# A change to a kernel

A Trainium2 kernel in raw Bass. Each change is traced through the code before it is run; then its result is given, and at the end why.

## The inputs

From the reference program:

~~~python
D_MODEL = 1024
BATCH = 1
SEQ = 512
DEPTH = 2
HEAD_DIM = 64
N_HEADS = D_MODEL // HEAD_DIM
N_SB_HEADS = N_HEADS // 2
N_DIL_HEADS = N_HEADS - N_SB_HEADS
N_FOX_HEADS = N_HEADS
D_ATTN = N_HEADS * HEAD_DIM
D_FF = -(-8 * D_MODEL // (3 * 256)) * 256
ROPE_THETA = 500000.0
ROT_DIM = HEAD_DIM // 4
Q_BLOCK = 128
DIL_PATTERNS = ((128, 1), (512, 4), (2048, 16))
RMS_EPS = 1e-5
N_EVEN = (DEPTH + 1) // 2
N_ODD = DEPTH // 2
kernel_name = "hybrid_stickbreak_dilated_fox_trunk"
_drawn_inputs = setup_inputs
def setup_inputs(seed: int = 0) -> dict:
    key = jax.random.key(seed)
    ks = jax.random.split(key, 12)
    f32 = jnp.float32
    res_scale = (2.0 * DEPTH) ** -0.5
    x = jax.random.normal(ks[0], (BATCH, SEQ, D_MODEL), f32)
    norm_mix = 1.0 + 0.02 * jax.random.normal(ks[1], (DEPTH, D_MODEL), f32)
    w_qkv_even = jax.random.normal(ks[2], (N_EVEN, D_MODEL, 3 * D_ATTN), f32) * D_MODEL ** -0.5
    w_o_even = jax.random.normal(ks[3], (N_EVEN, D_ATTN, D_MODEL), f32) * (D_ATTN ** -0.5 * res_scale)
    w_qkvf_odd = jax.random.normal(ks[4], (N_ODD, D_MODEL, 3 * D_ATTN + N_FOX_HEADS), f32) * D_MODEL ** -0.5
    b_forget = jax.random.uniform(ks[5], (N_ODD, N_FOX_HEADS), f32, minval=1.0, maxval=4.0)
    w_o_odd = jax.random.normal(ks[6], (N_ODD, D_ATTN, D_MODEL), f32) * (D_ATTN ** -0.5 * res_scale)
    norm_ffn = 1.0 + 0.02 * jax.random.normal(ks[7], (DEPTH, D_MODEL), f32)
    w_ffn_in = jax.random.normal(ks[8], (DEPTH, D_MODEL, 2 * D_FF), f32) * D_MODEL ** -0.5
    w_ffn_out = jax.random.normal(ks[9], (DEPTH, D_FF, D_MODEL), f32) * (D_FF ** -0.5 * res_scale)
    norm_final = 1.0 + 0.02 * jax.random.normal(ks[10], (D_MODEL,), f32)
    return {"x": x, "norm_mix": norm_mix, "w_qkv_even": w_qkv_even, "w_o_even": w_o_even,
            "w_qkvf_odd": w_qkvf_odd, "b_forget": b_forget, "w_o_odd": w_o_odd,
            "norm_ffn": norm_ffn, "w_ffn_in": w_ffn_in, "w_ffn_out": w_ffn_out,
            "norm_final": norm_final}
def setup_inputs(seed=0):
    import zlib
    import numpy as np
    out = dict(_drawn_inputs(seed))
    spreads = {}
    factors = {'norm_mix': 6.966, 'norm_ffn': 4.958, 'norm_final': 2.922}
    for name, (base, spread) in spreads.items():
        noise = np.random.default_rng([zlib.crc32(name.encode()), seed]).standard_normal(out[name].shape)
        drawn = base * np.exp(spread * noise) if base else spread * noise
        out[name] = __import__('jax').numpy.asarray(drawn.astype(out[name].dtype))
    for name, factor in factors.items():
        out[name] = (out[name] * factor).astype(out[name].dtype)
    return out
~~~

## The kernel

This version passes the check below. Parts that the changes do not touch are left out, as marked.

~~~python
from contextlib import ExitStack
import numpy as np
import concourse.bass as bass
from concourse import mybir
F32 = mybir.dt.float32
F32R = mybir.dt.float32r
BF16 = mybir.dt.bfloat16
ALU = mybir.AluOpType
ACT = mybir.ActivationFunctionType
AX = mybir.AxisListType.X
P = 128
D, T, DH, DFF, DEPTH = 1024, 512, 64, 2816, 2
NB = D // P
NT = T // P
NF = DFF // P
NPAIR = D // (2 * DH)
HEADS = 2 * NPAIR
STICK = NPAIR // 2
SCALE = DH ** -0.5
EPS = 1e-5
THETA = 500000.0
ROT = DH // 4
CONSTS = 7
MASKED = -1e30
POOL_OUT = 2
JOB = 8 * P
KW = [T - b * P for b in range(NT)]
KO = [sum(KW[:b]) for b in range(NT)]
# ... lines 29 to 31 left out
PACK = {4 * P: (0, 0), 3 * P: (1, 0), P: (1, 3 * P), 2 * P: (2, 0)}
KR, QR = (2, 3, 1, 0), (1, 0, 2, 3)
SIGNALS, DONE, PASSED = 3, (1, 2, 2, 3), (1, 3, 3, 4)
JV, JQK, JO, JIN, NOUT = 8, 2 * NPAIR, NB, 2 * NF, 3
# ... lines 36 to 40 left out
def loop(eng, start, end, body):
    if end - start == 1:
        body(start)
    elif end > start:
        with eng.Fori(start, end) as i:
            body(i)
def blk(i):
    return bass.ds(i, 1)
def trunk(nc, xt_d, gains_d, wa0_d, wa1_d, wf_d, win_d, wout_d, bf_d, rope_d, mult_d, masks_d, out_d):
    ctx = ExitStack()
    with ctx:
# ... lines 52 to 55 left out
        def sem(name):
            return ctx.enter_context(nc.semaphore(name))
# ... lines 58 to 68 left out
            assert used[0] <= NF * T
            return f_hi[:, a:a + n], f_lo[:, a:a + n]
        o_hi, o_lo = (v.rearrange("p (c t) -> p c t", c=NB) for v in parts(NB * T))
        pt = [parts(TRI) for _ in range(2)]
# ... lines 73 to 78 stand in the diff
        tmp = sb("tmp", [P, T])
        tmp2 = sb("tmp2", [P, T])
        tmp3 = sb("tmp3", [P, T])
        col_tmp = sb("col_tmp", [P, NT])
# ... lines 83 to 95 left out
        bforget = sb("bforget", [HEADS, 1])
# ... lines 97 to 100 left out
        f_rows = nc.dram_tensor("f_rows", (2, 4, HEADS, T), F32).ap()
        masks32 = v32[:, 0, :]
        zb = [[bank(f"zb{e}{b}") for b in range(3)] for e in range(2)]
        pb = bank("pb")
        ob = bank("ob")
        sums, col_sums = ob, zb[1][2]
# ... lines 107 to 111 left out
        def zt(e, w):
            b, at = PACK[w]
            return zb[e][b][:, at:at + w]
        x_loaded = [sem(f"x_loaded{i}") for i in range(4)]
        gains_loaded, const_loaded, const_ready, ones_ready = (sem(n) for n in ("gains_loaded", "const_loaded", "const_ready", "ones_ready"))
        w_loaded = [sem("w_loaded0"), sem("w_loaded1")]
        w_hi_ready, w_lo_ready, job_done = sem("w_hi_ready"), sem("w_lo_ready"), sem("job_done")
        h_hi_ready, h_lo_ready, x_new = sem("h_hi_ready"), sem("h_lo_ready"), sem("x_new")
        sq_ready, ssq_ready, ssq_summed, ln_done, rms_ready = (sem(n) for n in ("sq_ready", "ssq_ready", "ssq_summed", "ln_done", "rms_ready"))
        v_ready = sem("v_ready")
        qk_scaled, qk_hi_ready, qk_lo_ready, qk_dup_ready = (sem(n) for n in ("qk_scaled", "qk_hi_ready", "qk_lo_ready", "qk_dup_ready"))
        vs_hi_ready, vs_ready = sem("vs_hi_ready"), sem("vs_ready")
        z_ready, abs_ready, exp_done, ln_ready = (sem(n) for n in ("z_ready", "abs_ready", "exp_done", "ln_ready"))
        sp_ready, sp_hi_ready, sp_lo_ready = sem("sp_ready"), sem("sp_hi_ready"), sem("sp_lo_ready")
# ... lines 126 to 131 stand in the diff
        fg_step, fg_act, rows_stored, rows_loaded = (sem(n) for n in ("fg_step", "fg_act", "rows_stored", "rows_loaded"))
        eps_ready, col_ready, rms_raw, newton = sem("eps_ready"), sem("col_ready"), sem("rms_raw"), sem("newton")
        rows_clear, pool_out_ready = sem("rows_clear"), sem("pool_out_ready")
        rope_shuffled, rope_sin, mv2_clear = sem("rope_shuffled"), sem("rope_sin"), sem("mv2_clear")
# ... lines 136 to 141 stand in the diff
        def gate_cols(w):
            return w[:, g_job % 2, :].rearrange("p (c n) -> p c n", c=NB)[:, :, 0:HEADS]
        tmp_r = [v[0:HEADS, :] for v in (sp_hi[:, 0:T], sp_hi[:, T:2 * T], sp_lo[:, 0:T], sp_lo[:, T:2 * T], pt[1][0][:, 0:T])]
        block = ctx.enter_context(nc.Block())
# ... lines 146 to 150 left out
            return JOB0[L] + JATT[L]
        def ffn_out_job(L):
            return ffn_job(L) + JIN
        def own(e):
            return slice(DH * e, DH * (e + 1))
        def other(e):
            return own(1 - e)
        def is_st(kind, i):
            return (i % 2 == 1) == (kind == "stick")
        def pieces(eng, f_hi_part, f_lo_part, f_dup, L, kind, jn, which):
            def tiles(i):
                e = i // 2
                return e, (tmp, tmp2)[i % 2], (st if is_st(kind, i) else mv)[e]
            if f_hi_part:
                for i in which:
                    e, t, to = tiles(i)
                    eng.wait_ge(qk_scaled, jn * 2 + (L * HEADS + 1 + i % 2))
                    if not isinstance(jn, int) or jn > 0:
                        eng.wait_ge(z_ready, jn * (2 * SIGNALS) + (L * HEADS + e - 1) * SIGNALS)
                    f_hi_part(to[own(e), :], t[own(e), :]).then_inc(qk_hi_ready, 1)
            if f_lo_part:
                for i in which:
                    e, t, hi = tiles(i)
                    eng.wait_ge(qk_hi_ready, jn * 4 + (4 * L * NPAIR + i + 1))
                    out = st[e][other(e), :] if is_st(kind, i) else mv2[e][own(e), :]
                    f_lo_part(out, t[own(e), :], hi[own(e), :].bitcast(F32)).then_inc(qk_lo_ready, 1)
            if f_dup:
                for i in which:
                    e, t, hi = tiles(i)
                    if not is_st(kind, i) or kind == "fox":
                        eng.wait_ge(qk_hi_ready, jn * 4 + (4 * L * NPAIR + i + 1))
                        out = st2[e][own(e), :] if is_st(kind, i) else mv[e][other(e), :]
                        f_dup(out, hi[own(e), :].bitcast(F32)).then_inc(qk_dup_ready, 1)
        @block.sync
        def _(sp):
            def load(n0, di, half, src, width=JOB):
# ... lines 187 to 190 left out
                sp.dma_start(w_raw[:, s, 0:width], src).then_inc(w_loaded[s], 16)
            def loads(n0, count, dram, first):
                def two(i):
                    for e in range(2):
                        load(n0 + e, i * 2, i, dram[blk(i * 2 + (first + e))].rearrange("o p n -> p (o n)"))
                loop(sp, 0, count // 2, two)
# ... lines 197 to 206 left out
            def f_load(j):
                for e in range(2):
                    for ab, rows in enumerate((st2[e], mv2[e])):
                        sp.dma_start(rows[DH * (1 - e):DH * (1 - e) + 4, :].bitcast(F32),
                                     f_rows[ab][:, blk(j * 2 + e), :].rearrange("r o t -> r (o t)")).then_inc(rows_loaded, 16)
            for L in range(DEPTH):
# ... lines 213 to 216 left out
                else:
# ... lines 218 to 223 left out
                    one, hi, lo, nhi, nlo = (tmp_r[i] for i in range(5))
                    for ab, rows in enumerate(((one, one, hi, lo), (nhi, nlo, one, one))):
                        for r, src in enumerate(rows):
                            sp.dma_start(f_rows[ab, r], src.bitcast(F32)).then_inc(rows_stored, 16)
# ... lines 228 to 233 left out
                    def pair(j):
                        for e in range(2):
                            r = JV + 5 + e
                            load(n + 1 + r, j * 2, j, wa[blk(j * 2 + r)].rearrange("o p n -> p (o n)"))
                        sp.wait_ge(z_ready, j * (2 * SIGNALS) + (HEADS + 2) * SIGNALS)
                        f_load(j + 1)
                    loop(sp, 0, NPAIR - 1, pair)
# ... lines 241 to 252 left out
            for m in (0, 1, 2, NB - 2, 3, 4, 5, NB - 1):
# ... lines 254 to 257 left out
                sp.dma_start(out_d[:, m, :], v32[:].rearrange("p a b -> p (a b)")[:, m * T:(m + 1) * T]).then_inc(out_stored, 16)
            sp.wait_ge(out_stored, 16 * NB)
        @block.tensor
        def _(pe):
            mm = nc.tensor.matmul
# ... lines 263 to 265 left out
            def product(out, s, chunks, hi, lo, start=True, stop=True, wait=None, at=0, ends=True):
                for c, k in enumerate(chunks, at):
# ... lines 268 to 270 left out
                    mm(out, wh, hi[:, k, :], start=start and c == at, stop=False)
                    mm(out, wh, lo[:, k, :], start=False, stop=False)
                    last = mm(out, wl, hi[:, k, :], start=False, stop=stop and c == at + len(chunks) - 1)
                if ends:
                    last.then_inc(job_done, 1)
# ... lines 276 to 280 left out
            def sum_squares(stage, cols):
                pe.wait_ge(ssq_ready, (stage + 1) * NB)
                last = mm(sums[:], ones[:], ssq[:], start=True, stop=True)
                if cols:
                    for t in range(NT):
                        last = mm(col_sums[:, t:t + 1], ssq[:, t * P:(t + 1) * P], ones[:, 0:1], start=True, stop=True)
                last.then_inc(ssq_summed, 1)
# ... lines 288 to 293 left out
            def scores(kind, S, e):
                order = list(range(NT) if kind != "stick" else reversed(range(NT)))
                for b in order:
                    at, w, move = ((slice(b * P, (b + 1) * P), KW[b], slice(b * P, T)) if kind == "stick" else
                                   (slice(b * P, (b + 1) * P), QW[b], slice(0, QW[b])))
                    out = zt(e, w)
                    mm(out, st[e][:, at], mv[e][:, move], start=w != 3 * P, stop=False, skip_group_check=True)
                    mm(out, (st2 if kind == "fox" else st)[e][:, at], mv2[e][:, move], start=False, stop=False,
                       skip_group_check=True)
                for n, b in enumerate(order):
                    w = KW[b] if kind == "stick" else QW[b]
                    mask, at = ((m_strict[:], slice(0, P)) if kind == "stick" else
                                (m_dil[:, T - w:T], slice(0, w)) if kind == "dil" else (m_causal[:], slice(w - P, w)))
                    last = mm(zt(e, w)[:, at], ident_b[:], mask, start=False, stop=True, skip_group_check=True)
                    if n:
                        last.then_inc(z_ready, 1)
            def suffix_sums(S, e):
                pe.wait_ge(sp_hi_ready, S * NT + NT)
                pe.wait_ge(sp_lo_ready, S * NT + NT)
                for b in reversed(range(NT)):
                    out = zt(e, KW[b])
                    for later in range(b + 1, NT):
                        for v in (sp_hi, sp_lo):
                            mm(out[:, (later - b) * P:KW[b]], neg_one, v[:, KO[later]:KO[later] + KW[later]],
                               start=False, stop=False, skip_group_check=True)
                    for v in (sp_hi, sp_lo):
                        last = mm(out, neg_tri, v[:, KO[b]:KO[b] + KW[b]],
                                  start=False, stop=v is sp_lo, skip_group_check=True)
                    if b < NT - 1:
                        last.then_inc(second_ready, 1)
            def transposes(S, e):
                pe.wait_ge(rows_ready, (S - 2 * STICK) * NT + NT)
                for b in range(NT):
                    for k in reversed(range(b + 1)):
                        last = nc.tensor.transpose(zt(e, KW[k])[:, (b - k) * P:(b - k + 1) * P],
                                                   s32[e][:, QO[b] + k * P:QO[b] + (k + 1) * P], ident[:])
                        if b == NT - 1 and k in (2, 0):
                            last.then_inc(second_ready, 2 - k // 2)
            def second(kind, S, e):
                (suffix_sums if kind == "stick" else transposes)(S, e)
            def values(S, kind, e):
                hi, lo = pt[e]
                for n, b in enumerate(KR):
                    X = S if kind == "stick" else S - 2 * STICK
# ... lines 338 to 347 stand in the diff
                    pe.wait_ge(o_lo_ready, L * HEADS + 2 * k + 2)
                job = out_job(L) + n
                job_ready(job, 0)
                product(outs[n][:], job % 2, blocks, o_hi, o_lo, start=blocks[0] == 0, stop=blocks[-1] == NB - 1, wait=wait,
                        at=blocks[0], ends=blocks[-1] == NB - 1)
            def pair(L, kind, j, before=None, projects=2, first=False, fill=(), ropes=False):
                for e in range(2):
                    S = j * 2 + (L * HEADS + e)
                    pe.wait_ge(qk_lo_ready, j * 4 + (4 * L * NPAIR + 2 * e + 2))
                    pe.wait_ge(qk_dup_ready, j * 4 + (2 * NPAIR + 2 * e + 2) if kind == "fox" else j * 2 + (e + 1))
                    if e == 0 and kind == "fox":
                        pe.wait_ge(rows_loaded, j * 64 + 64)
                    if not first:
                        read(before, S - 2)
                    scores(kind, S, e)
                    if not (first and e == 0):
                        second(before if e == 0 else kind, S - 1, 1 - e)
                    if e < projects:
# ... lines 366 to 369 left out
                        else:
                            pe.wait_ge(qk_scaled, j * 2 + (L * HEADS + 3 + e))
                        product(pb[:], n0 % 2, range(NB), h_hi, h_lo)
                    elif fill:
                        if fill[0][0] == 0:
                            pe.wait_ge(qk_scaled, (L + 1) * HEADS)
# ... lines 376 to 383 stand in the diff
            pe.wait_ge(ones_ready, 1)
            for L in range(DEPTH):
                stage = 2 * L
                n = JOB0[L] + L
# ... lines 388 to 391 left out
                for half in range(2):
                    for c2 in range(4):
# ... lines 394 to 396 left out
                        for c in range(2):
# ... lines 398 to 401 left out
                            for t in range(NT):
                                out, tt = vb[half][t][:], slice(t * P, (t + 1) * P)
# ... lines 404 to 407 left out
                                mm(out, h_hi[:, k, tt], wh, start=k == 0, stop=False)
                                mm(out, h_hi[:, k, tt], wl, start=False, stop=False)
                                last = mm(out, h_lo[:, k, tt], wh, start=False, stop=k == NB - 1)
                        last.then_inc(job_done, 1)
# ... lines 412 to 420 left out
                if L == 0:
# ... lines 422 to 424 left out
                    loop(pe, 1, STICK - 1, lambda j: pair(0, "stick", j, "stick"))
                    pair(0, "stick", STICK - 1, "stick", ropes=True)
                    pair(0, "dil", STICK, "stick", ropes=True)
                    loop(pe, STICK + 1, NPAIR - 2, lambda j: pair(0, "dil", j, "dil", ropes=True))
                    pair(0, "dil", NPAIR - 2, "dil", projects=1, fill=FILL[0], ropes=True)
                    pair(0, "dil", NPAIR - 1, "dil", projects=0, fill=FILL[1])
                else:
                    pair(1, "fox", 0, first=True)
                    loop(pe, 1, NPAIR - 2, lambda j: pair(1, "fox", j, "fox"))
                    pair(1, "fox", NPAIR - 2, "fox", projects=1, fill=FILL[0])
                    pair(1, "fox", NPAIR - 1, "fox", projects=0, fill=FILL[1])
                S = (L + 1) * HEADS
                read("fox", S - 2)
# ... lines 438 to 446 stand in the diff
                def added(stage, i, e):
                    pe.wait_ge(x_new, i * 2 + ((stage - 1) * NB + e - 1))
                nj = out_job(L)
                def out_tiles(i):
                    for e in range(2):
                        added(stage + 1, i, e)
                        job_ready(nj + e, i * 2)
                        product(outs[e][:], (nj + e) % 2, range(NB), o_hi, o_lo)
                loop(pe, 1, NB // 2, out_tiles)
# ... lines 456 to 469 left out
                loop(pe, 1, NF // 2, in_tiles)
# ... lines 471 to 486 left out
                loop(pe, 1, NB // 2, ffn_tiles)
            sum_squares(2 * DEPTH, False)
        @block.scalar
        def _(act):
            f = nc.scalar.activation
            def alone():
                nc.scalar.nop(nofuse=True)
            def split(n0, di=0, half=0, width=JOB, view=None):
# ... lines 495 to 499 left out
                f(view(w_hi), view(w_raw), ACT.Copy).then_inc(w_hi_ready, 1)
            def squares(stage, m, e, first=False):
                if not first:
                    act.wait_ge(ssq_ready, m + (stage * NB - 1))
                    alone()
                f((tmp, tmp2)[e][:], x[:, m if isinstance(m, slice) else blk(m), :], ACT.Square).then_inc(sq_ready, 1)
            def gained(stage, m, e):
                g = gains[:, stage, blk(m)]
                if stage < 2 * DEPTH:
                    f(h_hi[:, blk(m), :], x[:, blk(m), :], ACT.Copy, scale=g).then_inc(h_hi_ready, 1)
                else:
                    f(y32[:, blk(m), :], x[:, blk(m), :], ACT.Copy, scale=g).then_inc(h_hi_ready, 1)
            def inverse_rms(stage, cols, lns):
                act.wait_ge(ssq_summed, stage + 1)
                f(rms[:], sums[:], ACT.Ln, bias=eps[:], scale=1.0 / D).then_inc(ln_done, 1)
                if cols:
                    f(rms_col[:], col_sums[:, 0:NT], ACT.Ln, bias=eps[:], scale=1.0 / D).then_inc(ln_done, 1)
                    act.wait_ge(ln_done, lns + 2)
# ... lines 518 to 528 stand in the diff
                    c = slice(KO[b], KO[b] + KW[b])
                    if kind == "stick":
                        f(s32[e][:, c], zt(e, KW[b]), ACT.Exp).then_inc(stick_exp, 1)
                    else:
                        f(pt[e][0][:, c], zt(e, KW[b]), ACT.Copy).then_inc(pt_hi_ready, 1)
            def hi_part(to, x):
                return f(to, x, ACT.Copy)
            def pair(L, kind, j, before=None, splits=True):
                for e in range(2):
# ... lines 538 to 552 stand in the diff
                        X = S - 2 * STICK
                        for n, b in enumerate(QR):
                            act.wait_ge(max_ready, X * NT + PASSED[n])
                            sums = {"accum_out": rsum[:, b:b + 1]} if kind == "fox" else {}
                            f(buf[:, QO[b]:QO[b] + QW[b]], zt(e, QW[b]), ACT.Exp,
                              bias=nmax[:, b:b + 1], **sums).then_inc(rows_exp, 1)
                    if splits and kind != "stick":
                        pieces(act, hi_part, None, None, L, kind, j + 1, range(1, 4) if e else range(1))
                    if splits and kind == "stick":
                        split(first_qk_job(L) + 4 + e, j * 2, j)
                    if kind == "dil":
                        for n, b in enumerate(QR):
                            act.wait_ge(rows_inv, X * NT + (n + 1))
                            c = slice(QO[b], QO[b] + QW[b])
                            f(buf[:, c], buf[:, c], ACT.Copy, scale=rinv[:, b:b + 1]).then_inc(rows_ready, 1)
                    if kind == "stick":
                        for n, b in enumerate(KR):
                            act.wait_ge(abs_ready, S * NT + (n + 1))
                            c = slice(KO[b], KO[b] + KW[b])
                            f(buf[:, c], buf[:, c], ACT.Exp, scale=-1.0).then_inc(exp_done, 1)
                        for n, b in enumerate(KR):
                            act.wait_ge(exp_done, S * NT + (n + 1))
                            c = slice(KO[b], KO[b] + KW[b])
# ... lines 576 to 587 left out
            for dst, a, b in ((m_dil[:], 0, T), (m_causal[:], T, T + P), (m_strict[:], T + P, T + 2 * P),
                              (ident_b[:], T + 2 * P, T + 3 * P), (ident[:], T + 2 * P, T + 3 * P), (neg_tri, T + 3 * P, D)):
                f(dst, masks32[:, a:b], ACT.Copy).then_inc(const_ready, 1)
            f(neg_one, ones[:], ACT.Copy, scale=-1.0).then_inc(const_ready, 1)
            for L in range(DEPTH):
# ... lines 593 to 595 left out
                if L == 1:
# ... lines 597 to 605 left out
                    f(tmp_r[0], fg_one, ACT.Copy).then_inc(fg_act, 1)
                    act.wait_ge(fg_step, 7)
                    f(tmp_r[3], tmp_r[1].bitcast(F32), ACT.Copy, scale=-1.0).then_inc(fg_act, 1)
                    f(tmp_r[4], tmp_r[2].bitcast(F32), ACT.Copy, scale=-1.0).then_inc(fg_act, 1)
                for c in range(1 + L, JV):
# ... lines 611 to 616 left out
                    if c == 4:
                        act.wait_ge(col_ready, L + 1)
                        act.wait_ge(job_done, n + 4)
                        for t in range(NT):
                            f(v32[:, t, 0:T], vb[0][t][:], ACT.Copy, scale=rms_col[:, t:t + 1]).then_inc(v_ready, 1)
                act.wait_ge(job_done, n + JV)
                for t in range(NT):
                    f(v32[:, t, T:D], vb[1][t][:], ACT.Copy, scale=rms_col[:, t:t + 1]).then_inc(v_ready, 1)
# ... lines 625 to 627 left out
                if L == 0:
                    pair(0, "stick", 0)
                    loop(act, 1, STICK, lambda j: pair(0, "stick", j, "stick"))
                    pair(0, "dil", STICK, "stick")
                    loop(act, STICK + 1, NPAIR - 1, lambda j: pair(0, "dil", j, "dil"))
                    pair(0, "dil", NPAIR - 1, "dil", splits=False)
                else:
                    pair(1, "fox", 0)
                    loop(act, 1, NPAIR - 1, lambda j: pair(1, "fox", j, "fox"))
# ... lines 637 to 643 stand in the diff
                    if stage == 2 * DEPTH:
                        squares(stage, m, e)
                    gained(stage, m, e)
                    if stage < 2 * DEPTH:
# ... lines 648 to 653 left out
                loop(act, 0, NB // 2, out_tiles)
                nj = ffn_job(L)
                def in_tile(i, first=False):
# ... lines 657 to 667 left out
                    alone()
                    f(f_hi[:].rearrange("p (c t) -> p c t", c=NF)[:, blk(i), :], tmp[:], ACT.Copy).then_inc(f_hi_ready, 1)
                in_tile(0, first=True)
                loop(act, 1, NF, in_tile)
                nj = ffn_out_job(L)
                def ffn_tiles(i, last=False):
                    for e in range(2):
                        for c in range(NOUT):
                            k = NOUT * e + c + 1
                            if last and L == DEPTH - 1 and k == 2 * NOUT:
                                break
                            a, b = OUT_CHUNKS[k % NOUT]
                            if last and k == 2 * NOUT:
# ... lines 681 to 684 left out
                loop(act, 0, NB // 2 - 1, ffn_tiles)
                ffn_tiles(NB // 2 - 1, last=True)
# ... lines 687 to 689 left out
        def _(dve):
            v = nc.vector
            def split(n0, di=0, width=JOB, view=None):
# ... lines 693 to 695 left out
                v.tensor_tensor(view(w_lo), view(w_raw), view(w_hi).bitcast(F32), ALU.subtract).then_inc(w_lo_ready, 1)
            def gained(stage, m):
                dve.wait_ge(h_hi_ready, m + (stage * NB + 1))
                v.scalar_tensor_tensor(h_lo[:, blk(m), :], x[:, blk(m), :], gains[:, stage, blk(m)],
                                       h_hi[:, blk(m), :].bitcast(F32), ALU.mult, ALU.subtract).then_inc(h_lo_ready, 1)
            def refine(stage, cols):
# ... lines 702 to 707 left out
                def steps(y, sums, t):
                    step(v.tensor_tensor(t, y, y, ALU.mult))
                    step(v.scalar_tensor_tensor(t, sums, D * EPS, t, ALU.add, ALU.mult))
                    step(v.tensor_scalar(t, t, -0.5 / D, 1.5, ALU.mult, ALU.add))
# ... lines 712 to 714 left out
                steps(rms[:], sums[:], tmp3[:]).then_inc(rms_ready, 1)
# ... lines 716 to 718 left out
            def scaled(L, kind, j, e, src=pb, alone=True):
                dve.wait_ge(job_done, j * 2 + (first_qk_job(L) + e + 1))
                sc, to = ((SCALE, tmp), (1.0, tmp2))[e]
                if kind == "dil":
                    r = (j - STICK) * 2 + e
                    v.scalar_tensor_tensor(to[:], src[:], sc, cosr[:], ALU.mult, ALU.mult)
                    v.stream_shuffle(tmp3[:], src[:], SWAP).then_inc(rope_shuffled, 1)
                    if alone:
                        dve.wait_ge(rope_shuffled, r + 1)
                        v.scalar_tensor_tensor(tmp3[:], tmp3[:], sc, sinr[:], ALU.mult, ALU.mult).then_inc(rope_sin, 1)
                        dve.wait_ge(rope_sin, r + 1)
                        v.tensor_tensor(to[:], to[:], tmp3[:], ALU.add).then_inc(qk_scaled, 1)
                else:
# ... lines 732 to 741 stand in the diff
                    hi, lo = pt[e]
                    if kind == "stick":
                        dve.wait_ge(stick_exp, S * NT + (n + 1))
                        v.tensor_copy(hi[:, c], s32[e][:, c]).then_inc(a_hi_ready, 1)
                    else:
                        dve.wait_ge(pt_hi_ready, (S - 2 * STICK) * NT + PASSED[n])
                        v.tensor_tensor(lo[:, c], zt(e, KW[b]), hi[:, c].bitcast(F32), ALU.subtract).then_inc(pt_lo_ready, 1)
            def pair(L, kind, j, next_kind, before=None, splits=True):
                for e in range(2):
                    S = j * 2 + (L * HEADS + e)
                    X = S - 2 * STICK
                    buf = s32[e]
                    if next_kind:
                        dve.wait_ge(qk_lo_ready, j * 4 + (4 * L * NPAIR + 4))
                        if next_kind == kind == "dil":
# ... lines 757 to 764 stand in the diff
                        for n, b in enumerate(QR):
                            dve.wait_ge(z_ready, S * SIGNALS + DONE[n])
                            v.tensor_reduce(nmax[:, b:b + 1], zt(e, QW[b]), AX, ALU.max, negate=True).then_inc(max_ready, 1)
                    if kind == "stick":
                        pieces(dve, v.tensor_copy, lo_part, v.tensor_copy, L, next_kind, j + 1, range(1, 4) if e else range(1))
                    if before or e == 1:
                        finish(before if e == 0 else kind, S - 1, 1 - e)
                    if kind != "stick" and next_kind:
                        pieces(dve, None, None, v.tensor_copy, L, next_kind, j + 1, range(1, 4) if e else range(1))
                    if splits and kind == "stick":
                        split(first_qk_job(L) + 4 + e, j * 2)
                    if kind == "stick":
                        if before or e == 1:
                            dve.wait_ge(second_ready, S * SIGNALS)
                        def high(n):
                            b = KR[n]
                            dve.wait_ge(sp_ready, S * NT + (n + 1))
                            c = slice(KO[b], KO[b] + KW[b])
                            v.tensor_copy(sp_hi[:, c], buf[:, c]).then_inc(sp_hi_ready, 1)
                        for n, b in enumerate(KR):
                            dve.wait_ge(ln_ready, S * NT + (n + 1))
                            c = slice(KO[b], KO[b] + KW[b])
                            v.scalar_tensor_tensor(buf[:, c], zt(e, KW[b]), 0.0, buf[:, c], ALU.max, ALU.add).then_inc(sp_ready, 1)
# ... lines 788 to 790 left out
                    else:
# ... lines 792 to 794 left out
                        def normalised(n):
                            b = QR[n]
                            dve.wait_ge(rows_inv, X * NT + (n + 1))
                            c = slice(QO[b], QO[b] + QW[b])
                            v.tensor_scalar(buf[:, c], buf[:, c], rinv[:, b:b + 1], None, ALU.mult).then_inc(rows_ready, 1)
                        for n, b in enumerate(QR):
                            dve.wait_ge(rows_exp, X * NT + (n + 1))
                            c = slice(QO[b], QO[b] + QW[b])
                            if kind == "dil":
# ... lines 804 to 812 left out
                        if kind == "dil":
# ... lines 814 to 818 left out
            for e in range(2):
                last = v.memset(mv2[e][other(e), :].bitcast(F32), 0.0)
            last.then_inc(mv2_clear, 1)
# ... lines 822 to 827 left out
            for L in range(DEPTH):
# ... lines 829 to 831 left out
                if L == 1:
# ... lines 833 to 837 left out
                    v.tensor_tensor(fg_z, logits[0:HEADS, :], rms[0:HEADS, :], ALU.mult).then_inc(fg_step, 1)
                    dve.wait_ge(fg_step, 1)
                    v.tensor_scalar(fg_z, fg_z, bforget[:], None, ALU.add).then_inc(fg_step, 1)
# ... lines 841 to 843 left out
                    v.scalar_tensor_tensor(fg_z, fg_z, 0.0, fg_soft, ALU.min, ALU.subtract).then_inc(fg_step, 1)
                    split(n + 2)
                    dve.wait_ge(fg_step, 4)
                    v.tensor_tensor_scan(fg_sum, fg_one, fg_z, 0.0, ALU.mult, ALU.add).then_inc(fg_step, 1)
# ... lines 848 to 850 left out
                    v.tensor_tensor(tmp_r[2], fg_sum, tmp_r[1].bitcast(F32), ALU.subtract).then_inc(fg_step, 1)
# ... lines 852 to 864 left out
                kind = ("stick", "fox")[L]
                split(fq + 1)
                scaled(L, kind, 0, 0, src=first_tiles[0])
                split(fq + 2)
                scaled(L, kind, 0, 1, src=first_tiles[1])
                pieces(dve, v.tensor_copy, lo_part, v.tensor_copy, L, kind, 0, range(4))
                split(fq + 3)
                if L == 0:
                    pair(0, "stick", 0, "stick")
                    loop(dve, 1, STICK - 1, lambda j: pair(0, "stick", j, "stick", "stick"))
                    pair(0, "stick", STICK - 1, "dil", "stick")
                    pair(0, "dil", STICK, "dil", "stick")
                    loop(dve, STICK + 1, NPAIR - 1, lambda j: pair(0, "dil", j, "dil", "dil"))
                    pair(0, "dil", NPAIR - 1, None, "dil", splits=False)
                else:
                    pair(1, "fox", 0, "fox")
                    loop(dve, 1, NPAIR - 1, lambda j: pair(1, "fox", j, "fox", "fox"))
# ... lines 882 to 888 stand in the diff
                    if between:
                        between()
                    if stage < 2 * DEPTH:
                        gained(stage, m)
# ... lines 893 to 899 left out
                loop(dve, 1, NB // 2, out_tiles)
                nj = ffn_job(L)
                def in_tile(i, e, first=False):
# ... lines 903 to 921 left out
                    v.tensor_tensor(f_lo[:].rearrange("p (c t) -> p c t", c=NF)[:, blk(i), :], tmp[:],
                                    f_hi[:].rearrange("p (c t) -> p c t", c=NF)[:, blk(i), :].bitcast(F32),
                                    ALU.subtract).then_inc(f_lo_ready, 1)
# ... lines 925 to 929 left out
                loop(dve, 1, NF // 2, in_tiles)
                nj = ffn_out_job(L)
                def ffn_tiles(i, last=False):
                    for e in range(2):
                        for c in range(NOUT):
                            k = NOUT * e + c + 1
                            if last and L == DEPTH - 1 and k == 2 * NOUT:
                                break
                            a, b = OUT_CHUNKS[k % NOUT]
                            if last and k == 2 * NOUT:
# ... lines 940 to 943 left out
                loop(dve, 0, NB // 2 - 1, ffn_tiles)
                ffn_tiles(NB // 2 - 1, last=True)
# ... lines 946 to 949 left out
        def _(pool):
            g = nc.gpsimd
            def squares(stage, m, e, first=False):
# ... lines 953 to 958 left out
                else:
                    pool.wait_ge(ssq_ready, m + stage * NB)
                    g.tensor_tensor(ssq[:], ssq[:], sq, ALU.add).then_inc(ssq_ready, 1)
            def stage_squares(stage):
# ... lines 963 to 966 left out
                loop(pool, 1, NB // 2, two)
            def low(S, e, ready, hi, lo, done):
                for n, b in enumerate(KR):
                    pool.wait_ge(ready, S * NT + (n + 1))
                    c = slice(KO[b], KO[b] + KW[b])
                    g.tensor_tensor(lo[:, c], s32[e][:, c], hi[:, c].bitcast(F32), ALU.subtract).then_inc(done, 1)
            def weights(S, e):
                low(S, e, a_hi_ready, *pt[e], a_lo_ready)
            def stick_pair(j, first=False):
                for e in range(2):
                    S = j * 2 + e
                    if not (first and e == 0):
                        weights(S - 1, 1 - e)
# ... lines 980 to 986 stand in the diff
                        pool.wait_ge(rope_shuffled, r + 1)
                        g.tensor_tensor(tmp3[:], tmp3[:], (sin_q, sinr[:])[e], ALU.mult).then_inc(rope_sin, 1)
                        pool.wait_ge(rope_sin, r + 1)
                        to = (tmp, tmp2)[e]
                        g.tensor_tensor(to[:], to[:], tmp3[:], ALU.add).then_inc(qk_scaled, 1)
                        pool.wait_ge(qk_scaled, j * 2 + (3 + e))
                    n0 = first_qk_job(L) + 4 + e
                    s = n0 % 2
                    pool.wait_ge(w_hi_ready, j * 2 + (n0 + 1))
# ... lines 996 to 1001 stand in the diff
                    for i in (range(1, 4) if e else range(1)):
                        if i:
                            pool.wait_ge(qk_lo_ready, j * 4 + (4 * L * NPAIR + 4 + i))
                        pieces(pool, None, lo_part, None, L, kind, j + 1, range(i, i + 1))
                    pool.wait_ge(qk_lo_ready, j * 4 + (4 * L * NPAIR + 5 + (3 if e else 0)))
            stage_squares(0)
            stick_pair(0, first=True)
            loop(pool, 1, STICK, stick_pair)
            pool.wait_ge(rope_ready, 3)
            softmax_pair(0, "dil", STICK, finish=True)
            loop(pool, STICK + 1, NPAIR - 1, lambda j: softmax_pair(0, "dil", j))
            for stage in range(1, 2 * DEPTH + 1):
                stage_squares(stage)
                if stage == 2:
                    pool.wait_ge(job_done, JOB0[1])
                    pool.wait_ge(ssq_ready, 3 * NB)
                    for side, rows in enumerate((st2[0], mv2[0], st2[1], mv2[1])):
                        if side == 2:
# ... lines 1020 to 1026 stand in the diff
def _tables():
    q = np.arange(P)[:, None]
    k = np.arange(T)[None, :] - (T - P)
    dist = q - k
    mult = ((dist >= 0) & (dist <= 128)).astype(np.float32)
    mult += (dist >= 0) & (dist % 4 == 0)
    mult += (dist >= 0) & (dist % 16 == 0)
    dil = np.where(mult > 0, 0.0, MASKED)
# ... lines 1035 to 1038 left out
    masks = np.concatenate([dil, causal, strict, np.eye(P), tri], 1).astype(np.float32)
# ... lines 1040 to 1045 left out
    for h in (0, DH):
# ... lines 1047 to 1057 left out
def kernel(x, norm_mix, w_qkv_even, w_o_even, w_qkvf_odd, b_forget, w_o_odd, norm_ffn, w_ffn_in, w_ffn_out, norm_final):
# ... lines 1059 to 1063 left out
    wf = a(w_qkvf_odd)[0][:, 3 * D:].reshape(NB, P, HEADS).transpose(1, 0, 2)
# ... lines 1065 to 1085 left out
~~~

## The check

Each version is built for the chip and then run in the instruction-level simulator with its race detector on. The run must end, and the outputs must be finite and agree with the reference within bounds. A version can fail by a data race, a semaphore race, a deadlock, NaN or inf, wrong values, a read of memory that it has not written, or a refusal by the build. The simulator fills memory that was never written with NaN and refuses most reads of bytes that still belong to an earlier tile. The race detector takes semaphore waits and drains, with what follows from them, as order. Queue order serves between TensorE's matmuls and transposes, except in the row-tile case below; on another engine it does not order a compute instruction's write after an earlier compute instruction's read, whatever the distance. It also counts as data races, when nothing orders them, two engines on one PSUM bank and 32-partition quadrant, reads included; two matmuls from different row tiles of one tiling mode into one bank and quadrant; and two Pool instructions in which different Q7 cores both read or both write the same 16 partitions, the cores being counted from each operand's start partition. A wait on an engine's compute instruction covers its earlier compute instructions. Most reads of SBUF or PSUM bytes last written under another tensor's name are refused, padding included.

## Change 1, to the kernel above

~~~diff
--- before.py
+++ after.py
@@ -73,6 +73,7 @@
         sp_hi, sp_lo = parts(TRI)
         st, mv, mv2, st2 = (parts(T) for _ in range(4))
         v_hi, v_lo = (v.rearrange("p (c t) -> p c t", c=NT) for v in parts(NT * P))
+        v_st = (v_hi, v_lo)
         neg_tri, neg_one = parts(P)
         v32 = sb("v32", [P, NT, D])
         s32 = [sb(f"s32_{i}", [P, TRI]) for i in range(2)]
@@ -126,6 +127,7 @@
         max_ready, rows_exp, rows_mult, rows_inv, rows_ready = (sem(n) for n in ("max_ready", "rows_exp", "rows_mult", "rows_inv", "rows_ready"))
         a_hi_ready, a_lo_ready = sem("a_hi_ready"), sem("a_lo_ready")
         second_ready, stick_exp, pt_hi_ready, pt_lo_ready = (sem(n) for n in ("second_ready", "stick_exp", "pt_hi_ready", "pt_lo_ready"))
+        o_moved, o_added = sem("o_moved"), sem("o_added")
         o_summed, o_hi_ready, o_lo_ready = sem("o_summed"), sem("o_hi_ready"), sem("o_lo_ready")
         g_scaled, g_sig, g_silu, u_scaled, act_ready, f_hi_ready, f_lo_ready = (sem(n) for n in (
             "g_scaled", "g_sig", "g_silu", "u_scaled", "act_ready", "f_hi_ready", "f_lo_ready"))
@@ -136,6 +138,7 @@
         rope_ready, out_ready, out_stored = sem("rope_ready"), sem("out_ready"), sem("out_stored")
         f_gate, f_sig, f_silu, f_up = s32[0][:, 0:T], s32[0][:, T:2 * T], s32[1][:, 0:T], s32[1][:, T:2 * T]
         fg_z, fg_soft, fg_sum, fg_one = (v[0:HEADS, :] for v in (f_gate, f_sig, f_silu, f_up))
+        o32 = tmp3
         sin_q = ssq[:]
         y32 = v32[:].rearrange("p a b -> p (a b)").rearrange("p (m t) -> p m t", m=NB)
         g_job = JOB0[1]
@@ -338,10 +341,20 @@
                     pe.wait_ge(a_hi_ready if kind == "stick" else pt_hi_ready, X * NT + (n + 1))
                     pe.wait_ge(a_lo_ready if kind == "stick" else pt_lo_ready, X * NT + (n + 1))
                     out, c = ob[:, b * P:T], slice(KO[b], KO[b] + KW[b])
-                    mm(out, v_hi[:, b, :], hi[:, c], start=n == 0, stop=False, skip_group_check=True)
-                    mm(out, v_hi[:, b, :], lo[:, c], start=False, stop=False, skip_group_check=True)
-                    last = mm(out, v_lo[:, b, :], hi[:, c], start=False, stop=n == NT - 1, skip_group_check=True)
+                    if kind == "fox":
+                        mm(out, v_st[e][:, b, :], hi[:, c], start=n == 0, stop=False, skip_group_check=True)
+                        last = mm(out, v_st[e][:, b, :], lo[:, c], start=False, stop=n == NT - 1, skip_group_check=True)
+                    else:
+                        mm(out, v_hi[:, b, :], hi[:, c], start=n == 0, stop=False, skip_group_check=True)
+                        mm(out, v_hi[:, b, :], lo[:, c], start=False, stop=False, skip_group_check=True)
+                        last = mm(out, v_lo[:, b, :], hi[:, c], start=False, stop=n == NT - 1, skip_group_check=True)
                 last.then_inc(o_summed, 1)
+            def ob_read(kind, S):
+                if kind == "fox":
+                    pe.wait_ge(o_added, S - HEADS)
+                else:
+                    pe.wait_ge(o_hi_ready, S)
+                    pe.wait_ge(o_lo_ready, S)
             def out_part(L, n, blocks):
                 def wait(k):
                     pe.wait_ge(o_hi_ready, L * HEADS + 2 * k + 2)
@@ -376,8 +389,7 @@
                         out_part(L, 0, fill[e - projects])
                     if not (first and e == 0):
                         if not first:
-                            pe.wait_ge(o_hi_ready, S - 1)
-                            pe.wait_ge(o_lo_ready, S - 1)
+                            ob_read(kind, S - 1)
                         if e == 1:
                             pe.wait_ge(vs_ready, j + (L * NPAIR + 1))
                         values(S - 1, before if e == 0 else kind, 1 - e)
@@ -438,9 +450,8 @@
                 out_part(L, 1, range(0, 2))
                 second("fox", S - 1, 1)
                 out_part(L, 1, range(2, 5))
-                pe.wait_ge(o_hi_ready, S - 1)
-                pe.wait_ge(o_lo_ready, S - 1)
-                values(S - 1, "fox", 1)
+                ob_read(("dil", "fox")[L], S - 1)
+                values(S - 1, ("dil", "fox")[L], 1)
                 out_part(L, 1, range(5, 6))
                 out_part(L, 0, range(7, 8))
                 out_part(L, 1, range(6, 8))
@@ -518,11 +529,18 @@
                     f(rms_col[:], rms_col[:], ACT.Exp, scale=-0.5)
                 act.wait_ge(ln_done, lns + 1)
                 f(rms[:], rms[:], ACT.Exp, scale=-0.5).then_inc(rms_raw, 1)
-            def heads_out(S, e, at):
+            def heads_out(kind, S, e, at):
                 act.wait_ge(o_summed, S + 1)
+                if kind == "fox":
+                    act.wait_ge(o_lo_ready, S - 1)
+                    f(o32[own(e), :], ob[other(e), :], ACT.Copy).then_inc(o_moved, 1)
+                else:
+                    alone()
+                    f(o_hi[own(e), at, :], ob[own(e), :], ACT.Copy).then_inc(o_hi_ready, 1)
+            def heads_hi(S, e, at):
+                act.wait_ge(o_added, S + (1 - HEADS))
                 alone()
-                r = slice(DH * e, DH * (e + 1))
-                f(o_hi[r, at, :], ob[r, :], ACT.Copy).then_inc(o_hi_ready, 1)
+                f(o_hi[own(e), at, :], o32[own(e), :], ACT.Copy).then_inc(o_hi_ready, 1)
             def finish(kind, S, e):
                 for n, b in enumerate(KR):
                     act.wait_ge(second_ready, S * SIGNALS + DONE[n])
@@ -538,15 +556,22 @@
                     S = j * 2 + (L * HEADS + e)
                     buf = s32[e]
                     if before:
-                        heads_out(S - 2, e, blk(j - 1))
+                        heads_out(before, S - 2, e, blk(j - 1))
                     if e == 1:
-                        f(v_hi[:], v32[:, :, bass.ds(j * P, P)], ACT.Copy).then_inc(vs_hi_ready, 1)
+                        if kind == "fox":
+                            for h in range(2):
+                                last = f(v_st[h][:, :, own(h)], v32[:, :, bass.ds(j * P + h * DH, DH)], ACT.Copy)
+                            last.then_inc(vs_hi_ready, 1)
+                        else:
+                            f(v_hi[:], v32[:, :, bass.ds(j * P, P)], ACT.Copy).then_inc(vs_hi_ready, 1)
                     if splits and kind != "stick":
                         split(first_qk_job(L) + 4 + e, j * 2, j)
                     if kind == "stick":
                         for n, b in enumerate(KR):
                             act.wait_ge(z_ready, S * SIGNALS + DONE[n])
                             f(buf[:, KO[b]:KO[b] + KW[b]], zt(e, KW[b]), ACT.Abs).then_inc(abs_ready, 1)
+                    if before == "fox":
+                        heads_hi(S - 2, e, blk(j - 1))
                     if before or e == 1:
                         finish(before if e == 0 else kind, S - 1, 1 - e)
                     if kind != "stick":
@@ -637,7 +662,9 @@
                     pair(1, "fox", NPAIR - 1, "fox", splits=False)
                 finish("fox", (L + 1) * HEADS - 1, 1)
                 for e in range(2):
-                    heads_out((L + 1) * HEADS - 2 + e, e, blk(NPAIR - 1))
+                    heads_out(("dil", "fox")[L], (L + 1) * HEADS - 2 + e, e, blk(NPAIR - 1))
+                    if L == 1:
+                        heads_hi((L + 1) * HEADS - 2 + e, e, blk(NPAIR - 1))
                 def tail(stage, m, e):
                     act.wait_ge(x_new, m + ((stage - 1) * NB + 1))
                     alone()
@@ -732,10 +759,16 @@
                     v.scalar_tensor_tensor(to[:], src[:], sc, rms[:], ALU.mult, ALU.mult).then_inc(qk_scaled, 1)
             def lo_part(to, x, hi):
                 return v.tensor_tensor(to, x, hi, ALU.subtract)
-            def heads_out(S, e, at):
-                dve.wait_ge(o_hi_ready, S + 1)
-                r = slice(DH * e, DH * (e + 1))
-                v.tensor_tensor(o_lo[r, at, :], ob[r, :], o_hi[r, at, :].bitcast(F32), ALU.subtract).then_inc(o_lo_ready, 1)
+            def heads_out(kind, S, e, at, low=True):
+                src = ob
+                if kind == "fox":
+                    src = o32
+                    dve.wait_ge(o_moved, S + (1 - HEADS))
+                    v.tensor_tensor(o32[own(e), :], ob[own(e), :], o32[own(e), :], ALU.add).then_inc(o_added, 1)
+                if low:
+                    dve.wait_ge(o_hi_ready, S + 1)
+                    v.tensor_tensor(o_lo[own(e), at, :], src[own(e), :], o_hi[own(e), at, :].bitcast(F32),
+                                    ALU.subtract).then_inc(o_lo_ready, 1)
             def finish(kind, S, e):
                 for n, b in enumerate(KR):
                     c = slice(KO[b], KO[b] + KW[b])
@@ -757,8 +790,14 @@
                             dve.wait_ge(qk_scaled, j * 2 + (2 + e))
                         scaled(L, next_kind, j + 1, e, alone=kind == "stick")
                     if before:
-                        heads_out(S - 2, e, blk(j - 1))
-                    if e == 1:
+                        heads_out(before, S - 2, e, blk(j - 1), low=kind != "fox" or not splits)
+                    if e == 1 and kind == "fox":
+                        dve.wait_ge(vs_hi_ready, j + (L * NPAIR + 1))
+                        for h in range(2):
+                            last = v.tensor_tensor(v_st[h][:, :, other(h)], v32[:, :, bass.ds(j * P + h * DH, DH)],
+                                                   v_st[h][:, :, own(h)].bitcast(F32), ALU.subtract)
+                        last.then_inc(vs_ready, 1)
+                    elif e == 1:
                         dve.wait_ge(vs_hi_ready, j + (L * NPAIR + 1))
                         v.tensor_tensor(v_lo[:], v32[:, :, bass.ds(j * P, P)], v_hi[:].bitcast(F32), ALU.subtract).then_inc(vs_ready, 1)
                     if kind != "stick":
@@ -882,7 +921,7 @@
                     pair(1, "fox", NPAIR - 1, None, "fox", splits=False)
                 finish("fox", (L + 1) * HEADS - 1, 1)
                 for e in range(2):
-                    heads_out((L + 1) * HEADS - 2 + e, e, blk(NPAIR - 1))
+                    heads_out(("dil", "fox")[L], (L + 1) * HEADS - 2 + e, e, blk(NPAIR - 1))
                 def tail(stage, m, e, done, di, between=None):
                     dve.wait_ge(job_done, di + (done + 1))
                     v.tensor_tensor(x[:, blk(m), :], x[:, blk(m), :], outs[e][:], ALU.add).then_inc(x_new, 1)
@@ -980,7 +1019,7 @@
                     low(S, e, sp_hi_ready, sp_hi, sp_lo, sp_lo_ready)
             def lo_part(to, x, hi):
                 return g.tensor_tensor(to, x, hi, ALU.subtract)
-            def softmax_pair(L, kind, j, finish=False):
+            def softmax_pair(L, kind, j, finish=False, first=False):
                 for e in range(2):
                     if kind == "dil":
                         r = (j - STICK) * 2 + (2 + e)
@@ -996,6 +1035,12 @@
                     pool.wait_ge(w_lo_ready, j * 2 + n0)
                     g.tensor_tensor(w_lo[:, s], w_raw[:, s], w_hi[:, s].bitcast(F32), ALU.subtract).then_inc(w_lo_ready, 1)
                     pool.wait_ge(w_lo_ready, j * 2 + (n0 + 1))
+                    if kind == "fox" and not first:
+                        S = j * 2 + (HEADS + e - 2)
+                        pool.wait_ge(o_hi_ready, S + 1)
+                        g.tensor_tensor(o_lo[own(e), blk(j - 1), :], o32[own(e), :], o_hi[own(e), blk(j - 1), :].bitcast(F32),
+                                        ALU.subtract).then_inc(o_lo_ready, 1)
+                        pool.wait_ge(o_lo_ready, S + 1)
                     if finish and e == 0:
                         weights(2 * STICK - 1, 1)
                         pool.wait_ge(a_lo_ready, 2 * STICK * NT)
@@ -1020,7 +1065,8 @@
                             pool.wait_ge(rows_clear, 2)
                         g.memset(rows[other(side // 2), :].bitcast(F32), 0.0).then_inc(rows_clear, 1)
                     pool.wait_ge(rows_clear, 4)
-                    loop(pool, 0, NPAIR - 1, lambda j: softmax_pair(1, "fox", j))
+                    softmax_pair(1, "fox", 0, first=True)
+                    loop(pool, 1, NPAIR - 1, lambda j: softmax_pair(1, "fox", j))
             pool.wait_ge(rms_ready, 2 * DEPTH + 1)
             for m in range(NB - POOL_OUT, NB):
                 g.tensor_tensor(y32[:, m, :], y32[:, m, :], rms[:], ALU.mult).then_inc(pool_out_ready, 1)
~~~

### Trace

1. Hunks in order.
 - `v_st` names the pair (v_hi, v_lo).
 - New semaphores `o_moved`, `o_added`.
 - `o32 = tmp3`.
 - PE `values` for fox: two matmuls per block on `v_st[e]`; new `ob_read`.
 - PE pair and tail: the o_hi/o_lo waits before `values` become `ob_read`.
 - ACT `heads_out` moves ob[other(e)] into o32[own(e)]; `heads_hi` writes o_hi.
 - ACT pair: fox writes v_st halves; `heads_hi` comes after the split.
 - ACT tail: the same two calls.
 - DVE `heads_out` adds into o32, with optional o_lo.
 - DVE pair: `low=kind != "fox" or not splits`, and v_st lo halves.
 - DVE tail.
 - Pool `softmax_pair`: o_lo for fox, `first` flag, pair 0 peeled.

2. Arithmetic of the new product. For head e, v_st[e][:, :, own(e)] holds the rounded V and v_st[e][:, :, other(e)] the remainder, both taken from v32 columns j*P + h*DH. The output rows own(e) of ob get Vhi·(hi+lo) and rows other(e) get Vlo·(hi+lo). Their sum is the old result plus the small lo·lo term. ACT copies other to own and DVE adds. Each DVE add has one PSUM and one SBUF input, both starting at partition 64e, so operands are legal. All 128 columns of each v_st are written, so no stale column is used.

3. Are v_st bytes overwritten while PE reads them? In pair j, e=1, ACT first runs `heads_out(before, S - 2, ...)`, which waits `o_summed` for head 1 of pair j-1, the last reader of v_st[1]; v_st[0] was read earlier. DVE writes the other halves after `vs_hi_ready`, which ACT raises on the second of its two copies and which covers the first. PE waits `vs_ready` j+9 before head 0 of pair j. For pair 0 the last readers are layer 0's FFN output products, already covered by ACT's `x_new` waits in layer 0's `tail`. Closed.

4. ob reuse. HEADS=16. Values of head S-1 need head S-2 read. `o_added >= S-1-16` counts fox heads 16..S-2. For S=19 that is 2, heads 16 and 17. DVE's add waits `o_moved`, so both the ACT and DVE reads precede it. For S=17 `first` skips the wait, and nothing of fox has used ob. The tail waits S-1-16=15 before head 31. No bank conflict follows, since ACT's move and DVE's add are ordered.

5. o32 reuse. ACT's move for head S waits `o_lo_ready >= S-1`, meaning heads through S-2, the previous owner of that half. The o_lo instruction itself waits `o_hi_ready`, so heads_hi's read is also covered. For S=16 and 17 the last earlier tmp3 users are DVE refine steps, before the vs_ready increment that PE waited on. Closed, provided the count means what it says.

6. Who increments `o_lo_ready`? Layer 0: DVE, 16 times. Fox pairs j=1..6: Pool, for head index 2j+14+e, that is 16..27. Fox pair 7 has splits=False, so DVE does 28 and 29, then 30 and 31 in the tail. Totals agree, 32. The DVE-to-Pool change is far apart: Pool's 16 waits o_hi_ready 17, after layer 0. The question is whether DVE's increment for 28 is ordered after Pool's for 27.

7. Pool's 27 is in `softmax_pair` j=6, e=1: after w_lo work, `pool.wait_ge(o_hi_ready, S + 1)` =28, subtract, inc, `pool.wait_ge(o_lo_ready, S + 1)` =28, then lo pieces of pair 7. DVE's 28 is in pair 7, e=0. It waits `o_moved >= 13`, then `o_hi_ready >= 29`.
 - ACT's move of 28 waits `o_summed >= 29` and `o_lo_ready >= 27`, which only covers heads through 26.
 - ACT's heads_hi of 28 waits `o_added >= 13`, a DVE increment.
 - PE's values(28) is in pair 6, e=1. Its waits are pt parts, vs_ready, and `ob_read` with o_added >= 12. The old wait there, `o_lo_ready >= 28`, is gone for fox.

8. Could something else carry the order? DVE's usual `qk_lo_ready` wait stands under `if next_kind:`, and pair 7 passes None. Pair 6's qk_lo wait, 6*4+32+4=60, covers pieces of pair 6, made by Pool in pair 5. PE's wait for pair 7's lo pieces is in PE pair 7, after values(28). ACT's hi pieces for pair 7 wait qk_scaled and z_ready, neither of them Pool's. The w jobs Pool splits in pair 6 are first+16 and first+17, which are out tiles 2 and 3, used later. So the printed chain does not pass through Pool's 27.

9. One unseen candidate remains: FILL[0], issued by PE in pair 6, e=1 before values(28), waits `o_lo_ready >= 16+2k+2`. Only k=5 would require 28. FILL is among left-out lines; the three fills share blocks 0..6, so whether FILL[0] reaches 5 is not shown.

10. Effect if unordered. With 27 counted increments, the 28th may be Pool's (head 27) or DVE's (head 28). Pool's wait for 28 can be met by DVE's increment before Pool's own subtract has ended. ACT's move of 29, `o_lo_ready >= 28`, also waits for o_summed 30, which lies behind PE pair 7's qk_lo waits. Pool's increments for the last three of those pieces follow its wait for 28, and that wait is the one in doubt. This is a wait that different increments can meet.

11. Deadlock check. ACT's move in pair j needs Pool's o_lo of pair j-1's trip, which needs ACT's heads_hi and DVE's add of that earlier trip. In the tail, ACT finishes 31 before moving 30, and PE issues second(31) before its ob_read. No cycle.

12. Pool's o_lo reads o32 and o_hi and writes o_lo, all SBUF, all from the same start partition. The two halves touch disjoint partitions.

13. Data paths, counts and values hold together. The weak point is the hand-over of `o_lo_ready` from Pool (head 27) to DVE (head 28), with the old PE wait removed and next_kind None. Unless the unseen FILL[0] carries the order, a semaphore race is the likely first failure.

Verdict before the run: it fails with a semaphore race (chance of passing: 36 in 100).

### Result

The version failed with a semaphore race.

~~~text
SemaphoreRace: DVE (I-7304) increments semaphore 150:o_lo_ready from 28 to 29 and is not ordered after Pool (I-8059)'s wait for it >= 28, which can be met by Pool (I-8049) (incremented it to 28) and also by this update: on hardware the wait may pass after either.
~~~

## Trying a fix

Steps 6 to 10 found this: DVE's `o_lo_ready` increment to 29 belongs to head 28, Pool's to 28 to head 27, and Pool's wait is `S + 1` = 28. DVE must wait for 28 before `heads_out` subtracts; that serves ACT's wait for 28 too.

~~~diff
--- before.py
+++ after.py
@@ -767,4 +767,6 @@
                     v.tensor_tensor(o32[own(e), :], ob[own(e), :], o32[own(e), :], ALU.add).then_inc(o_added, 1)
                 if low:
+                    if kind == "fox":
+                        dve.wait_ge(o_lo_ready, S)
                     dve.wait_ge(o_hi_ready, S + 1)
                     v.tensor_tensor(o_lo[own(e), at, :], src[own(e), :], o_hi[own(e), at, :].bitcast(F32),
~~~

For head 28 the new wait counts exactly 16 increments of layer 0 and Pool's 12, so DVE's increment to 29 follows every counted one. Heads 29 to 31 wait only for earlier increments. Pool's subtract for head 27 needs nothing from DVE's pair 7, so no cycle appears. It also orders later `tmp3` writes after Pool's `o32` read. The remaining risk is a second fault hidden behind this one, perhaps in left-out lines; that seems small. Chance of passing: 87 in 100.

The patched version passed the check.

The pass confirms that a DVE wait on the same count removes the race; it does not isolate what each later head's wait adds, and the patched version was not run on a chip. "DVE must wait for 28" is too strong: a wait for that count on ACT before `heads_hi` of head 28 would also order it. The patch cures the fault, keeps the change whole, and gives up any overlap of DVE's subtract for head 28 with Pool's for head 27.

## Why change 1 failed

For a wait for at least a count, an increment that the wait did not count is safe when it is ordered after the wait or after the increments that the wait counted. DVE's first increment in the last pair had neither order. The race detector's message names the two increments that can meet Pool's wait. Before the change DVE alone raised `o_lo_ready`, in head order.

Harm on a chip is unclear: an early pass of Pool's wait is real, since engines are unsynchronized, but the printed lines show no certain stale read.

The trace in hindsight. Steps 6, 7 and 10 decided it, with the conclusion of step 8.

Step 8 is likely false in "out tiles 2 and 3, used later". `JQK` is 16, so first+16 and first+17 are likely out tiles 0 and 1, and the part on tile 0 that PE issues in pair 6 already uses the first of them; the definition of `out_job` is left out. The conclusion stands, because both `w_lo_ready` increments precede Pool's subtract for head 27.

Step 9 rested on the left-out FILL; the result settles that it does not supply the order. Steps 7 and 9 looked for order after Pool's increment, which is enough, and the patched version supplies just that.

To carry over. When a change passes one counting semaphore from one engine's increments to another's, check that the new engine's first increment is ordered after the old engine's last increment, or after every wait which that last increment was to meet, especially in a peeled last trip where usual waits drop out.
